# A change to a kernel

A Trainium2 kernel in raw Bass. Each change is traced through the code before it is run; then its result is given, and at the end why.

## The inputs

From the reference program:

~~~python
D_MODEL = 1024
BATCH = 1
SEQ = 512
DEPTH = 2
DEC_BATCH = 8
DEC_SEQ = 4
PAST_LEN = 256
PAGE_SIZE = 128
N_EVEN = (DEPTH + 1) // 2
N_ODD = DEPTH // 2
A_WIDTH = D_MODEL // 4
A_KERNEL = 3
DIL_GROUPS = ((128, 1), (512, 4), (2048, 16))
N_GROUPS_B = len(DIL_GROUPS)
HEADS_PER_GROUP = 4
HEAD_DIM = 64
B_QKV = N_GROUPS_B * HEADS_PER_GROUP * HEAD_DIM
B_OUT = HEADS_PER_GROUP * HEAD_DIM
IN_COLS = 3 * A_WIDTH + 3 * B_QKV
MIX_OUT = A_WIDTH + B_OUT
C_WIDTH = D_MODEL
C_KERNEL = 31
N_EXPERT_GROUPS = 4
EXPERTS_PER_GROUP = 8
N_EXPERTS = N_EXPERT_GROUPS * EXPERTS_PER_GROUP
TOP_K_IN_GROUP = 2
D_EXPERT = D_MODEL // 4
RMS_EPS = 1e-6
LN_EPS = 1e-5
NEG_INF = -1e30
kernel_name = "hybrid_shortconv_dilated_conformer_hmoe_step"
~~~

The reference program's inputs, by name, type and shape:

~~~text
x_prompt: float32 [1, 512, 1024]
x_sample: float32 [8, 4, 1024]
state_shortconv: float32 [1, 8, 2, 256]
cache_kv_w128: float32 [1, 8, 128, 2, 4, 64]
cache_kv_w512: float32 [1, 8, 256, 2, 4, 64]
cache_kv_w2048: float32 [1, 8, 256, 2, 4, 64]
state_conformer: float32 [1, 8, 30, 1024]
g_mix: float32 [2, 1024]
g_ffn: float32 [2, 1024]
g_final: float32 [1024]
w_in: float32 [1, 1024, 3072]
conv_a_w: float32 [1, 3, 256]
w_out: float32 [1, 512, 1024]
w_pw1: float32 [1, 1024, 2048]
b_pw1: float32 [1, 2048]
dw_w: float32 [1, 31, 1024]
dw_b: float32 [1, 1024]
ln_g: float32 [1, 1024]
ln_b: float32 [1, 1024]
w_pw2: float32 [1, 1024, 1024]
b_pw2: float32 [1, 1024]
w_router_group: float32 [2, 1024, 4]
b_router_group: float32 [2, 4]
w_router_expert: float32 [2, 1024, 32]
b_router_expert: float32 [2, 32]
w_gate: float32 [2, 32, 1024, 256]
w_up: float32 [2, 32, 1024, 256]
w_down: float32 [2, 32, 256, 1024]
~~~

## The kernel

This version passes the check below. Parts that the changes do not touch are left out, as marked.

~~~python
from contextlib import ExitStack
import concourse.bass as bass
import numpy as np
from concourse import mybir
F32 = mybir.dt.float32
BF16 = mybir.dt.bfloat16
I32 = mybir.dt.int32
ALU = mybir.AluOpType
ACT = mybir.ActivationFunctionType
AX = mybir.AxisListType
P = 128
D = 1024
KD = D // P
SEQ = 512
DEC_B, DEC_T = 8, 4
SAMPLES = DEC_B * DEC_T
TOK = SEQ + SAMPLES
TILES = 5
HALF = TOK // 2
ROWS = [P, P, P, P, SAMPLES]
# ... lines 21 to 24 left out
EXPERTS = 32
EGROUPS = 4
JOB = 64
ASSIGNED = 2 * TOK
MORE = (ASSIGNED - 1) // JOB
SLOT = 6144
SLOTS = 4
# ... lines 32 to 37 stand in the diff
KOFF = [0, 128, 384]
CACHED = 448
KV = 2 * CACHED + 4 * 256
C_ID, C_TRI, C_MEAN = 0, 128, 256
# ... lines 42 to 49 left out
V_BP1, V_DWB, V_LNG, V_LNB, V_CA, V_DW = 48, 64, 72, 80, 88, 94
V_RB = V_DW + KD * CK
V_RW = V_RB + 72
V_END = V_RW + 2 * KD * 64
# ... lines 54 to 58 left out
A_YT = A_U + 2 * 514 + 2 * 48
# ... lines 60 to 70 left out
B_U = KD * TOK
B_US = B_U + KD * UP
B_C = B_US + KD * DEC_B * US
B_SIG = B_C + KD * TOK
B_WIN = B_SIG + 2 * TOK
B_STD = B_WIN + SAMPLES * CK
B_ROW = B_STD + TOK
# ... lines 78 to 93 left out
def program(nc, x_in, w_mix0, kv_in, w_out, w_pw1, w_pw2, w_moe, smalls, consts, masks, rows, st_a, st_c,
            y_out, k_out, v_out, ua_p_out, ua_s_out, uc_p_out, uc_s_out):
    ctx = ExitStack()
    with ctx:
        def sb(name, shape, dt=F32):
            return ctx.enter_context(nc.sbuf_tensor(name, shape, dt))
        def sem(name):
            return ctx.enter_context(nc.semaphore(name))
        xn_dram = nc.dram_tensor("normed_rows", (TOK, D), F32, kind="Internal").ap()
        ys_dram = nc.dram_tensor("expert_outputs", ((EXPERTS + MORE) * JOB, D), F32, kind="Internal").ap()
        ring = sb("ring", [P, SLOTS, SLOT])
        X = sb("X", [P, TILES, D])
        cst = sb("cst", [P, C_END])
        sv = sb("sv", [P, V_END])
        ar = sb("ar", [P, ARENA])
# ... lines 109 to 119 left out
        def view(off, n, pat=None, parts=P, **dims):
            a = ar[0:parts, off:off + n]
            return a.rearrange(pat, **dims) if pat else a
# ... lines 123 to 131 left out
        dense_w = [sem(f"dense_w{c}") for c in range(4)]
        later_w = [sem(f"later_w{c}") for c in range(3)]
        wout_w = sem("wout_w")
        state_a_in = sem("state_a_in")
        state_c_in = sem("state_c_in")
        row_in = sem("row_in")
        zeros_made = sem("zeros_made")
        zeros_out = sem("zeros_out")
        outs_done = sem("outs_done")
# ... lines 141 to 146 left out
        xn_ready = sem("xn_ready")
        turned = sem("turned")
        hT_ready = sem("hT_ready")
# ... lines 150 to 172 left out
        o_done = sem("o_done")
        o_kept = sem("o_kept")
        wo_done = sem("wo_done")
        x_updated = sem("x_updated")
# ... lines 177 to 182 stand in the diff
        pe_conv_kept = sem("pe_conv_kept")
        sconv_made = sem("sconv_made")
        sconv_summed = sem("sconv_summed")
        sconv_kept = sem("sconv_kept")
# ... lines 187 to 193 left out
        pw2_done = sem("pw2_done")
        spread_kept = sem("spread_kept")
        y_ready = sem("y_ready")
        class Moe:
            def __init__(self):
# ... lines 199 to 217 left out
                self.w_in = [sem(f"w_in_{u}") for u in range(MSLOTS)]
# ... lines 219 to 223 left out
                self.down_done = sem("down_done")
                self.y_kept = sem("y_kept")
                self.y_out = [sem(f"y_out_{b}") for b in range(3)]
                self.gathered = [sem(f"gathered_{q}") for q in range(2 * TILES)]
                self.all_out = sem("all_out")
                self.combined = sem("combined")
        class Further:
            def __init__(self, n):
                self.ix = sem(f"ex_ix{n}")
                self.rows = sem(f"ex_rows{n}")
# ... lines 234 to 243 left out
        moe, ex = Moe(), [Further(0), Further(1)]
# ... lines 245 to 250 left out
        uS = view(A_U + 2 * 514, 96, "p (m b t) -> p m b t", m=2, b=DEC_B)
        yT = view(A_YT, 4 * TOK, "p (m t) -> p m t", m=4)
        qz = [view(A_QZ, 384, "p (g t) -> p g t", g=3),
              ring[:, 3, R_QZ:R_QZ + 384].rearrange("p (g t) -> p g t", g=3)]
        pT = [view(A_PT, 1280), ring[:, 3, R_PT:R_PT + 1280]]
        qbd = ring[:, 2, R_QBD:R_QBD + 1536].rearrange("p (g r b c) -> p g r b c", g=3, r=2, b=DEC_B)
        ps = ring[:, 2, R_PS:R_PS + 544]
        cu = view(B_U, KD * UP, "p (k t) -> p k t", k=KD)
        cs = view(B_US, KD * DEC_B * US, "p (k b t) -> p k b t", k=KD, b=DEC_B)
# ... lines 260 to 266 stand in the diff
        xt = view(M_XT, D, "p (k t) -> p k t", k=KD)
        sg = view(M_SG, P)
        av = [view(M_ACT + P * b, P) for b in range(2)]
        aT = view(M_AT, P)
        yj = [view(M_Y + 512 * b, 512) for b in range(3)]
        yg = [ring[:, q // 2, 4096 + D * (q % 2):4096 + D * (q % 2) + D] for q in range(8)] + [xg[0], xg[1]]
        xe = view(M_EX, D, parts=JOB)
# ... lines 274 to 276 left out
        def slot(u):
            return ring[:, u, :] if u < SLOTS else view(M_W + SLOT * (u - SLOTS), SLOT)
        def loads_before(n, u):
            return n * len(range(u, EXPERTS, MSLOTS))
        def over_experts(eng, body):
            body(0, True, MSLOTS)
            with eng.Fori(1, EXPERTS // MSLOTS) as it:
# ... lines 284 to 302 left out
        def wait_conv(eng, k):
            eng.wait_ge(sconv_kept, k + 1)
            if k in PE_CONV:
                eng.wait_ge(pe_conv_kept, PE_CONV.index(k) + 1)
            else:
                eng.wait_ge(conv_done, k + 1 - sum(c < k for c in PE_CONV))
# ... lines 309 to 320 left out
        def _(sp):
            sp.dma_start(cst[:, :], consts).then_inc(consts_in, 16)
            sp.dma_start(sv[:, :], smalls).then_inc(smalls_in, 16)
            for i in range(3):
                sp.wait_ge(x_in_done[i], 16)
            sp.dma_start(ring[:, 0, :], w_mix0[0]).then_inc(dense_w[0], 16)
            sp.dma_start(view(A_YT, 6 * P), masks).then_inc(masks_in, 16)
            sp.dma_start(ring[:, 1, :], w_mix0[1]).then_inc(dense_w[1], 16)
            sp.dma_start(ring[:, 2, :], w_mix0[2]).then_inc(dense_w[2], 16)
            sp.wait_ge(zeros_out, 16 * 8)
            sp.dma_start(ring[:, 3, :], w_mix0[3]).then_inc(dense_w[3], 16)
            for c, m in enumerate((6, 12, 17)):
                n = KV * (3 if c < 2 else 2)
                sp.wait_ge(proj_done, m)
                sp.dma_start(ring[:, c, 0:n], kv_in[c, :, 0:n]).then_inc(later_w[c], 16)
# ... lines 336 to 348 stand in the diff
                        sp.wait_ge(pw2_done, TILES)
                    sp.dma_start(ring[:, u, :], w_moe[n, u]).then_inc(moe.w_in[u], 16)
                sp.wait_ge(moe.xn_out, 16 * TILES * (n + 1))
                sp.wait_ge(moe.routers, n + 1)
                for u in range(SLOTS, MSLOTS):
                    sp.dma_start(slot(u), w_moe[n, u]).then_inc(moe.w_in[u], 16)
                def weights(it, jobs):
                    for u in range(jobs):
                        sp.wait_ge(moe.down_done, MSLOTS * it + (EXPERTS * n + u + 1 - MSLOTS))
                        sp.sem_inc(moe.seen, 1)
                        b = (u - 2) % MSLOTS
                        sp.wait_ge(moe.w_in[b], 16 * it + 16 * (loads_before(n, b) + (u >= 2)))
                        sp.dma_start(slot(u), w_moe[n, bass.ds(MSLOTS * it + u, 1), :, :].rearrange(
                            "a p c -> (a p) c")).then_inc(moe.w_in[u], 16)
                with sp.Fori(1, EXPERTS // MSLOTS) as it:
# ... lines 364 to 377 stand in the diff
                sp.dma_start(y_out[P * i:P * i + ROWS[i], :], view(D * i, D, parts=ROWS[i])).then_inc(outs_done, 16)
            sp.wait_ge(outs_done, 16 * (TILES + 7))
        @block.gpsimd
        def _(pool):
            nc.gpsimd.memset(ring[:, 3, 0:D], 0.0).then_inc(zeros_made, 1)
            pool.wait_ge(zeros_made, 1)
            pool.wait_ge(dense_w[1], 16)
            for t in range(8):
                o = EXPERTS * JOB + P * t
                pool.dma_start(ys_dram[o:o + P, :], ring[:, 3, 0:D]).then_inc(zeros_out, 16)
# ... lines 388 to 391 left out
            nc.gpsimd.memset(ring[:, 2, R_QBD:R_QBD + 1536], 0.0).then_inc(pool_link, 1)
            pool.wait_ge(pool_link, 2)
            made = 0
            for g in range(GROUPS):
                for r in range(2):
                    for hh in range(2):
                        for bb in range(2):
                            src = qkT[64 * hh:64 * hh + 64, 2 * g + r, SEQ:TOK].rearrange(
# ... lines 400 to 403 left out
                            nc.gpsimd.tensor_copy(dst, src).then_inc(qbd_made, 1)
# ... lines 405 to 420 left out
            def experts(n):
# ... lines 422 to 432 left out
                def further_rows(it, u):
# ... lines 434 to 437 left out
                    with pool.If(chunks > 0):
                        before = count(1)
                        with pool.Fori(0, chunks) as c:
# ... lines 441 to 446 left out
                            pool.indirect_dma_start(xe, None, xn_dram, bass.IndirectOffsetOnAxis(ixe[0:JOB, 0:1], 0)
                                                    ).then_inc(ex[n].rows, 16)
# ... lines 449 to 461 left out
                pool.wait_ge(moe.all_out, n + 1)
                for q in range(2 * TILES):
                    i, k = q // 2, q % 2
                    pool.indirect_dma_start(
                        yg[q][0:ROWS[i], :], None, ys_dram,
                        bass.IndirectOffsetOnAxis(ix[0:ROWS[i], i, k:k + 1], 0)).then_inc(moe.gathered[q], 16)
# ... lines 468 to 474 stand in the diff
                    pool.wait_ge(sconv_summed, c - 1)
                rows_ = cs[:, c, :, :]
                windows = bass.AP(rows_.tensor, rows_.offset, [rows_.ap[0], [US, DEC_B], [1, DEC_T], [1, CK]])
                taps = sv[:, V_DW + CK * c:V_DW + CK * c + CK]
                nc.gpsimd.tensor_tensor(win[c % 2], windows, bcast(taps[:, None, None, :], [P, DEC_B, DEC_T, CK]), ALU.mult
# ... lines 480 to 482 left out
        def _(act):
            for i in range(TILES):
                act.dma_start(X[0:ROWS[i], i, :], x_in[P * i:P * i + ROWS[i], :]).then_inc(x_in_done[i], 16)
            links = [0]
            def link(ins):
                links[0] += 1
                ins.then_inc(act_link, 1)
                act.wait_ge(act_link, links[0])
            def norm(call):
                act.wait_ge(stats_set, 1)
                xn = xn_of(call)
                for s, i in tiles_of(call):
                    r = ROWS[i]
                    if call % 2 and s == 0:
                        act.wait_ge(pw2_done if call == 3 else wo_done, 1)
# ... lines 498 to 506 left out
                    nc.scalar.activation(stat[0:r, 1, i:i + 1], stat[0:r, 0, i:i + 1], ACT.Sqrt, scale=1.0 / D,
                                         bias=eps[0:r, 0:1]).then_inc(root_ready, 1)
                    if call < 4:
                        act.wait_ge(inv_ready, TILES * call + s + 1)
                        nc.scalar.activation(xn[0:r, i, :], X[0:r, i, :], ACT.Copy,
                                             scale=stat[0:r, 2, i:i + 1]).then_inc(xn_ready, 1)
                    if call % 2:
                        act.wait_ge(xn_ready, TILES * call + s + 1)
                        act.dma_start(xn_dram[P * i:P * i + r, :], xn[0:r, i, :]).then_inc(moe.xn_out, 16)
            norm(0)
            for m in range(23):
                b = 2 * (m % 3)
                if m == 20:
                    act.wait_ge(ss_max, 1)
                    nc.scalar.activation(ps, ps, ACT.Exp, bias=vec[:, 0:1], accum_out=vec[:, 1:2]).then_inc(ss_exp, 1)
# ... lines 522 to 538 left out
                nc.scalar.activation(dst.rearrange("p (h t) -> p h t", h=2), psum[:, b:b + 2, 0:HALF],
                                     ACT.Copy, scale=SCALE if m < 6 else 1.0).then_inc(proj_kept, 1)
                if m == 11:
                    act.wait_ge(proj_kept, 12)
                    act.dma_start(k_out, qkT[:, 6:12, :]).then_inc(outs_done, 16)
                if m == 17:
                    act.wait_ge(proj_kept, 17)
                    act.dma_start(v_out[0:SEQ, :].rearrange("(i p) c -> p i c", p=P), vS[:, 0:4, :]
                                  ).then_inc(outs_done, 16)
                    act.dma_start(v_out[SEQ:TOK, :], vS[0:SAMPLES, 4, :]).then_inc(outs_done, 16)
            act.wait_ge(u_made, 6)
            act.dma_start(ua_p_out, uP[:, :, SEQ:SEQ + 2]).then_inc(outs_done, 16)
            act.dma_start(ua_s_out, uS[:, :, :, 4:6]).then_inc(outs_done, 16)
# ... lines 552 to 586 left out
            def experts(n):
# ... lines 588 to 598 left out
                def silu(it, u, first):
                    act.wait_ge(moe.gu_done, MSLOTS * it + (EXPERTS * n + u + 1))
                    if not first or u:
                        act.wait_ge(moe.act_ready, MSLOTS * it + (EXPERTS * n + u))
                    nc.scalar.activation(sg, psum[:, u % 2, 0:P], ACT.Silu).then_inc(moe.sg_ready, 1)
                def store(job, y, done):
                    rows = ys_dram.rearrange("(j r) c -> j r c", r=JOB)[bass.ds(job, 1), :, :].rearrange(
                        "a r c -> (a r) c")
                    for q in range(2):
                        act.dma_start(rows[:, 512 * q:512 * q + 512], y[64 * q:64 * q + 64, :]).then_inc(done, 16)
                def keep_y(it, u, first):
                    b = u % 3
                    act.wait_ge(moe.down_done, MSLOTS * it + (EXPERTS * n + u + 1))
# ... lines 612 to 614 left out
                    act.wait_ge(moe.y_kept, MSLOTS * it + (EXPERTS * n + u + 1))
# ... lines 616 to 642 left out
                if n == 1:
                    act.dma_start(gfin, rows[1:2, :].to_broadcast([P, D])).then_inc(row_in, 16)
# ... lines 645 to 647 left out
                                               for o in (EXPERTS - 1, 2 * EXPERTS - 1))
                act.wait_ge(ex[n].out, 32 * (before_last + further_chunks) + 1)
                act.sem_inc(moe.all_out, 1)
            act.wait_ge(outs_done, 16 * 5)
# ... lines 652 to 658 stand in the diff
                nc.scalar.activation(out, out, ACT.Identity, bias=sv[:, V_DWB + c:V_DWB + c + 1]
                                     ).then_inc(sconv_kept, 1)
            def keep_pe_conv(n):
                c = PE_CONV[n]
# ... lines 663 to 668 stand in the diff
                b = 2 * ((2 * c) % 3)
                act.wait_ge(z_done, 2 * c + 1)
                if c >= 2:
# ... lines 672 to 690 stand in the diff
                nc.scalar.activation(sq[:, k, :], cT[:, k, :], ACT.Square).then_inc(squared, 1)
            act.wait_ge(var_done, 1)
            nc.scalar.activation(std.rearrange("p (h t) -> p h t", h=2), psum[:, 4:6, 0:HALF], ACT.Sqrt,
                                 bias=eps[:, 1:2]).then_inc(std_ready, 1)
            for k in range(KD):
                act.wait_ge(scaled, k + 1)
                nc.scalar.activation(cT[:, k, :], cT[:, k, :], ACT.Silu, scale=sv[:, V_LNG + k:V_LNG + k + 1],
                                     bias=sv[:, V_LNB + k:V_LNB + k + 1]).then_inc(swish_done, 1)
            act.wait_ge(outs_done, 16 * 7)
# ... lines 700 to 703 left out
        def _(dve):
            links = [0]
            def link(ins):
                links[0] += 1
                ins.then_inc(dve_link, 1)
                dve.wait_ge(dve_link, links[0])
# ... lines 710 to 716 left out
            def norm(call, update):
# ... lines 718 to 722 left out
                for s in range(TILES + 1):
# ... lines 724 to 732 left out
                    if s:
                        t = order[s - 1]
                        r = ROWS[t]
                        for h in range(2):
                            dve.wait_ge(turned, 10 * call + 2 * (s - 1) + h + 1)
                            g = sv[:, V_GAIN + 8 * call + 4 * h:V_GAIN + 8 * call + 4 * h + 4]
                            nc.vector.tensor_tensor(
                                hT[:, 4 * h:4 * h + 4, P * t:P * t + r],
                                psum[:, turn_bank(call, s - 1, h), :].rearrange("p (k t) -> p k t", k=4)[:, :, 0:r],
                                bcast(g[:, :, None], [P, 4, r]), ALU.mult).then_inc(hT_ready, 1)
# ... lines 743 to 746 left out
            for g in (1, 2):
                src = view(A_YT + 2 * P * g, 2 * P)
                o = 3 * P + 4 * P * (g - 1)
                nc.vector.tensor_copy(mb[:, o:o + 3 * P].rearrange("p (j k) -> p j k", j=3),
                                      bcast(src[:, 0:P][:, None, :], [P, 3, P])).then_inc(masks_made, 1)
                nc.vector.tensor_copy(mb[:, o + 3 * P:o + 4 * P], src[:, P:2 * P]).then_inc(masks_made, 1)
            dve.wait_ge(masks_made, 6)
            for c in range(2):
# ... lines 755 to 760 left out
                nc.vector.tensor_tensor(uP[:, c, 2:2 + HALF], psum[:, b, 0:HALF], aIn[:, c, 0:HALF],
                                        ALU.mult).then_inc(u_made, 1)
                nc.vector.tensor_tensor(uP[:, c, 2 + HALF:2 + SEQ], psum[:, b + 1, 0:SEQ - HALF],
                                        aIn[:, c, HALF:SEQ], ALU.mult).then_inc(u_made, 1)
                nc.vector.tensor_tensor(
                    uS[:, c, :, 2:6], psum[:, b + 1, SEQ - HALF:HALF].rearrange("p (b t) -> p b t", b=DEC_B),
                    aIn[:, c, SEQ:TOK].rearrange("p (b t) -> p b t", b=DEC_B), ALU.mult).then_inc(u_made, 1)
# ... lines 768 to 771 left out
            nc.vector.tensor_reduce(vec[:, 0:1], ps, AX.X, ALU.max, negate=True).then_inc(ss_max, 1)
            dve.wait_ge(ss_exp, 1)
            link(nc.vector.reciprocal(vec[:, 2:3], vec[:, 1:2]))
            nc.vector.tensor_scalar(ps, ps, vec[:, 2:3], None, ALU.mult).then_inc(ss_norm, 1)
            dve.wait_ge(u_made, 6)
            dve.wait_ge(proj_kept, 21)
            for c in range(2):
# ... lines 779 to 788 left out
                nc.vector.tensor_tensor(yT[:, c, :], yT[:, c, :], gB[:, c, :], ALU.mult).then_inc(ya_made, 1)
            dve.wait_ge(so_turned, 1)
            for r in range(2):
                for hh in range(2):
                    for bb in range(2):
                        c = P * (2 * bb + r)
                        src = psum[64 * hh:64 * hh + 64, 0, c:c + P].rearrange("p (q c) -> p q c", q=4)
# ... lines 796 to 798 left out
                        nc.vector.tensor_copy(dst, src[:, :, o:o + 4]).then_inc(so_kept, 1)
            def maxima(n):
                dve.wait_ge(s_done, n + 1)
                nc.vector.tensor_reduce(vec[:, 4 + n % 2:5 + n % 2], scores_of(n), AX.X, ALU.max, negate=True
                                        ).then_inc(max_ready, 1)
            def normalise(n):
                sc = view(A_SC + 1280 * (n % 2), P * len(key_tiles(n)))
                dve.wait_ge(exp_done, n + 1)
                link(nc.vector.reciprocal(vec[:, 8 + n % 2:9 + n % 2], vec[:, 6 + n % 2:7 + n % 2]))
                nc.vector.tensor_scalar(sc, sc, vec[:, 8 + n % 2:9 + n % 2], None, ALU.mult).then_inc(p_ready, 1)
            maxima(0)
            for n in range(16):
                normalise(n)
                if n < 15:
                    maxima(n + 1)
            def add_from_psum(call, done):
# ... lines 815 to 820 stand in the diff
                                                ).then_inc(x_updated, 1)
                        return
                    dve.wait_ge(done, s + 1)
                    nc.vector.tensor_tensor(X[0:r, i, :], X[0:r, i, :],
                                            psum[0:r, b:b + 2, :].rearrange("p b c -> p (b c)"), ALU.add
                                            ).then_inc(x_updated, 1)
                return update
            def combine(n):
                def update(i):
                    r = ROWS[i]
                    for k in range(2):
                        q = 2 * i + k
                        dve.wait_ge(moe.gathered[q], 16 * (n + 1))
                        if k:
                            dve.wait_ge(moe.combined, TILES * n + i + 1)
                        nc.vector.scalar_tensor_tensor(out=X[0:r, i, :], in0=yg[q][0:r, :],
                                                       scalar=cw[0:r, i, k:k + 1], in1=X[0:r, i, :],
# ... lines 838 to 840 left out
            def experts(n):
# ... lines 842 to 961 left out
                def keep_rows(pair, first=False):
# ... lines 963 to 965 left out
                    for h in range(2):
                        g = sv[:, V_GPK + 8 * n + 4 * h:V_GPK + 8 * n + 4 * h + 4]
                        nc.vector.tensor_tensor(
                            xt[:, 4 * h:4 * h + 4, :],
                            psum[:, 3 + 4 * h, :].rearrange("p (k t) -> p k t", k=4),
                            bcast(g[:, :, None], [P, 4, P]), ALU.mult).then_inc(moe.rows_kept, 1)
                keep_rows(0, True)
                def gate_up(it, u, first):
                    dve.wait_ge(moe.sg_ready, MSLOTS * it + (EXPERTS * n + u + 1))
                    if not first or u >= 2:
                        dve.wait_ge(moe.at_done, MSLOTS * it + (EXPERTS * n + u - 1))
                    nc.vector.tensor_tensor(av[u % 2], sg, psum[:, u % 2, P:2 * P], ALU.mult
                                            ).then_inc(moe.act_ready, 1)
                def keep_at(it, u, first):
                    dve.wait_ge(moe.at_done, MSLOTS * it + (EXPERTS * n + u + 1))
                    if not first or u:
                        dve.wait_ge(moe.down_done, MSLOTS * it + (EXPERTS * n + u))
                    nc.vector.tensor_copy(aT, psum[:, 2, 0:P]).then_inc(moe.at_kept, 1)
                def further(it, u):
# ... lines 985 to 988 left out
                    with dve.If(chunks > 0):
                        before = count(1)
                        with dve.Fori(0, chunks) as c:
                            dve.wait_ge(ex[n].turned, before + c + 2)
                            nc.vector.tensor_tensor(
                                xeT, psum[:, 7, :].rearrange("p (k t) -> p k t", k=KD),
                                bcast(sv[:, V_GPK + 8 * n:V_GPK + 8 * n + 8][:, :, None], [P, KD, JOB]), ALU.mult
                                ).then_inc(ex[n].turns_kept, 1)
                            dve.wait_ge(ex[n].sg, before + c + 1)
                            nc.vector.tensor_tensor(ave, sge, psum[:, 6, P:2 * P], ALU.mult).then_inc(ex[n].act, 1)
                            dve.wait_ge(ex[n].at, before + c + 1)
                            nc.vector.tensor_copy(aTe, psum[:, 7, 0:P]).then_inc(ex[n].atk, 1)
                def body(it, first, jobs):
                    for u in range(jobs + 1):
                        if u < jobs:
                            gate_up(it, u, first)
                        if u % 2 and jobs == MSLOTS:
                            keep_rows(3 * it + (u // 2 + 1))
                        if u:
                            keep_at(it, u - 1, first)
                            further(it, u - 1)
                over_experts(dve, body)
            dve.wait_ge(outs_done, 16 * 5)
# ... lines 1012 to 1022 stand in the diff
                dve.wait_ge(z_done, 2 * c + 2)
                dve.wait_ge(sig_ready, c + 1)
                if c == 0:
                    dve.wait_ge(pool_link, 3)
                    dve.wait_ge(state_c_in, 16)
                s = sigm[:, c % 2, :]
                link(nc.vector.scalar_tensor_tensor(out=cu[:, c, CK - 1:CK - 1 + HALF], in0=psum[:, b, 0:HALF],
                                                    scalar=ba, in1=s[:, 0:HALF], op0=ALU.add, op1=ALU.mult))
                link(nc.vector.scalar_tensor_tensor(out=cu[:, c, CK - 1 + HALF:UP], in0=psum[:, b + 1, 0:SEQ - HALF],
                                                    scalar=ba, in1=s[:, HALF:SEQ], op0=ALU.add, op1=ALU.mult))
                nc.vector.scalar_tensor_tensor(
                    out=cs[:, c, :, CK - 1:US], in1=s[:, SEQ:TOK].rearrange("p (b t) -> p b t", b=DEC_B),
                    in0=psum[:, b + 1, SEQ - HALF:HALF].rearrange("p (b t) -> p b t", b=DEC_B),
                    scalar=ba, op0=ALU.add, op1=ALU.mult).then_inc(u_ready, 1)
# ... lines 1037 to 1050 stand in the diff
            def sample_sums(c):
                dve.wait_ge(sconv_made, c + 1)
                nc.vector.tensor_reduce(cT[:, c, SEQ:TOK].rearrange("p (b t) -> p b t", b=DEC_B), win[c % 2],
                                        AX.X, ALU.add).then_inc(sconv_summed, 1)
# ... lines 1055 to 1062 left out
            for k in range(KD):
                wait_conv(dve, k)
                nc.vector.tensor_tensor(cT[:, k, :].rearrange("p (h t) -> p h t", h=2),
                                        cT[:, k, :].rearrange("p (h t) -> p h t", h=2),
                                        psum[:, 2:4, 0:HALF], ALU.subtract).then_inc(centred, 1)
            dve.wait_ge(std_ready, 1)
            link(nc.vector.reciprocal(std, std))
            dve.wait_ge(centred, KD)
# ... lines 1071 to 1076 stand in the diff
            update = combine(1)
            update(0)
            for i in range(TILES):
                r = ROWS[i]
# ... lines 1081 to 1083 left out
                link(nc.vector.reciprocal(stat[0:r, 2, i:i + 1], stat[0:r, 1, i:i + 1]))
                nc.vector.scalar_tensor_tensor(out=view(D * i, D, parts=r), in0=X[0:r, i, :],
                                               scalar=stat[0:r, 2, i:i + 1], in1=gfin[0:r, :],
                                               op0=ALU.mult, op1=ALU.mult).then_inc(y_ready, 1)
        @block.tensor
        def _(pe):
            mm, tr = nc.tensor.matmul, nc.tensor.transpose
            pe.wait_ge(consts_in, 16)
            def turn(call, s):
                i = tiles_of(call)[s][1]
                r = ROWS[i]
                pe.wait_ge(xn_ready, TILES * call + s + 1)
                for h in range(2):
                    back = 1 if call % 2 else 2
                    if s >= back:
                        pe.wait_ge(hT_ready, 10 * call + 2 * (s - back) + h + 1)
# ... lines 1100 to 1109 left out
            pe.wait_ge(hT_ready, 10)
            hT = hT_of(0)
            def sample_scores():
                pe.wait_ge(proj_kept, 17)
                pe.wait_ge(qbd_made, 24)
                for c in range(3):
                    pe.wait_ge(later_w[c], 16)
# ... lines 1117 to 1132 left out
            for m in range(23):
# ... lines 1134 to 1137 left out
                if m in (0, 6, 12, 17):
                    pe.wait_ge(dense_w[chunk], 16)
# ... lines 1140 to 1238 left out
            def project(call, src, blocks, weights, done):
                for s, i in tiles_of(call):
                    r, b = ROWS[i], 2 * (s % 3)
                    if s >= 3:
                        pe.wait_ge(x_updated, TILES * (call - 1) + s - 2)
                    if s == 0:
                        for k in range(blocks):
                            if call == 3:
                                pe.wait_ge(swish_done, k + 1)
                            for q in range(4):
                                t = mm(psum[32 * q:32 * q + 32, b, 0:256], src[:, k, SEQ:TOK],
                                       weights(k, q // 2)[:, 256 * (q % 2):256 * (q % 2) + 256],
                                       start=k == 0, stop=k == blocks - 1, tile_position=(0, 32 * q))
                    for h in range(2 if s else 0):
                        for k in range(blocks):
                            t = mm(psum[0:r, b + h, :], src[:, k, P * i:P * i + r], weights(k, h),
                                   start=k == 0, stop=k == blocks - 1)
                    t.then_inc(done, 1)
                    if s:
                        turn(call, s - 1)
                turn(call, TILES - 1)
                pe.wait_ge(hT_ready, 10 * (call + 1))
# ... lines 1261 to 1265 left out
            def experts(n):
# ... lines 1267 to 1297 left out
                def turn_rows(it, v, first=False):
                    pe.wait_ge(moe.rows_in[v % 3], 16 * it + 16 * (n * len(range(v % 3, 16, 3)) + v // 3 + 1))
                    if not first:
                        pe.wait_ge(moe.rows_kept, MSLOTS * it + (2 * v + 32 * n))
# ... lines 1302 to 1306 left out
                def gate_up(it, u, first):
                    pe.wait_ge(moe.w_in[u], 16 * it + (16 * loads_before(n, u) + 16))
                    pe.wait_ge(moe.rows_kept, MSLOTS * it + (EXPERTS * n + 2 * (u // 2) + 2))
                    if not first or u >= 2:
                        pe.wait_ge(moe.act_ready, MSLOTS * it + (EXPERTS * n + u - 1))
# ... lines 1312 to 1318 left out
                def further(it, u, last):
# ... lines 1320 to 1324 left out
                    with pe.If(chunks > 0):
                        before = count(1)
                        with pe.Fori(0, chunks) as c:
                            pe.wait_ge(moe.rows_kept, MSLOTS * it + (EXPERTS * n + 2 * min(u // 2 + 2, last)))
                            pe.wait_ge(ex[n].rows, 16 * (before + c) + 16)
# ... lines 1330 to 1350 left out
                def turn_act(it, u, first):
                    pe.wait_ge(moe.act_ready, MSLOTS * it + (EXPERTS * n + u + 1))
                    if not first or u:
                        pe.wait_ge(moe.at_kept, MSLOTS * it + (EXPERTS * n + u))
                    tr(psum[:, 2, 0:P], av[u % 2], ident).then_inc(moe.at_done, 1)
                def down(it, u, first):
                    pe.wait_ge(moe.at_kept, MSLOTS * it + (EXPERTS * n + u + 1))
                    if not first or u >= 2:
                        pe.wait_ge(moe.y_kept, MSLOTS * it + (EXPERTS * n + u - 1))
# ... lines 1360 to 1364 left out
                    t.then_inc(moe.down_done, 1)
# ... lines 1366 to 1382 left out
            pe.wait_ge(hT_ready, 30)
            hT2 = hT_of(2)
            def conv(n):
                c = PE_CONV[n]
                pe.wait_ge(u_ready, c + 1)
                pe.wait_ge(diag_made, CK * (n + 1))
                for j in range(CK):
                    t = mm(psum[:, 6 + n, :], diag(n, j), cu[:, c, j:j + SEQ], start=j == 0, stop=j == CK - 1)
                t.then_inc(pe_conv_done, 1)
            for m in range(2 * KD):
                if m == 12:
                    conv(0)
                c, gate = m // 2, m % 2 == 0
# ... lines 1396 to 1408 stand in the diff
                        t = mm(psum[:, b + h, 0:HALF], w[:, k, o:o + P], hT2[:, k, HALF * h:HALF * h + HALF],
                               start=k == 0, stop=k == KD - 1)
                t.then_inc(z_done, 1)
            conv(1)
            pe.wait_ge(u_ready, KD)
            for k in range(KD):
                wait_conv(pe, k)
                for h in range(2):
                    t = mm(psum[:, 2 + h, 0:HALF], mean_of, cT[:, k, HALF * h:HALF * h + HALF], start=k == 0,
# ... lines 1418 to 1421 left out
                for h in range(2):
                    t = mm(psum[:, 4 + h, 0:HALF], mean_of, hT2[:, k, HALF * h:HALF * h + HALF], start=k == 0,
                           stop=k == KD - 1)
            t.then_inc(var_done, 1)
# ... lines 1426 to 1432 stand in the diff
    p = np.arange(P)
    c[:, C_ID:C_ID + P] = np.eye(P)
    c[:, C_TRI:C_TRI + P] = p[:, None] < p[None, :]
    c[:, C_MEAN:C_MEAN + P] = 1.0 / D
    neg = np.float32(NEG)
    b, i = p // 16, p % 4
    cols = np.arange(CACHED)
    ok = np.zeros((P, CACHED + 96), bool)
# ... lines 1441 to 1443 left out
    new = np.arange(32)
# ... lines 1445 to 1448 left out
    c[:, C_SM:C_SM + 544] = np.where(ok, 0, neg)
# ... lines 1450 to 1467 left out
    return np.concatenate([np.where(o, 0, NEG) for o in ok], 1).astype(np.float32)
# ... lines 1469 to 1471 left out
def kernel(**inputs):
# ... lines 1473 to 1475 left out
    cat, con = np.concatenate, np.ascontiguousarray
    arrays = {}
# ... lines 1478 to 1500 left out
    moe = np.empty((2, EXPERTS, P, SLOT), np.float32)
# ... lines 1502 to 1506 left out
    arrays["w_moe"] = moe
    def col(v):
        return v.reshape(-1, P).T
    def spread(v):
        return np.broadcast_to(v.reshape(1, -1), (P, v.size))
    router = [cat([a["w_router_group"][n], a["w_router_expert"][n], np.zeros((D, 28), np.float32)], 1)
              for n in range(2)]
    arrays["smalls"] = con(cat(
        [col(a["g_mix"][0]), col(a["g_ffn"][0]), col(a["g_mix"][1]), col(a["g_ffn"][1]),
         a["g_ffn"][0].reshape(P, KD), a["g_ffn"][1].reshape(P, KD), col(a["b_pw1"][0]), col(a["dw_b"][0]),
         col(a["ln_g"][0]), col(a["ln_b"][0]),
         a["conv_a_w"][0].reshape(3, 2, P).transpose(2, 1, 0).reshape(P, 6),
         a["dw_w"][0].reshape(CK, KD, P).transpose(2, 1, 0).reshape(P, KD * CK)]
        + [spread(cat([a["b_router_group"][n], a["b_router_expert"][n]])) for n in range(2)]
        + [blocks_of(r) for r in router], 1))
    arrays["consts"] = constants()
# ... lines 1523 to 1531 stand in the diff
    program(nc, *args)
    r = run_bass_kernel_spmd(nc, [arrays], core_ids=[0]).results[0]
    y, k, v, ua_p, ua_s, uc_p, uc_s = (np.asarray(r["out_" + n]) for n in outs)
    kv = np.stack([k.transpose(2, 1, 0).reshape(TOK, 3, 4, HD), v.reshape(TOK, 3, 4, HD)], 1)
    prompt, new = kv[0:SEQ], kv[SEQ:].reshape(DEC_B, DEC_T, 2, 3, 4, HD)
    p_kv = [con(prompt[SEQ - n:, :, g])[None, None] for g, n in enumerate((128, SEQ, SEQ))]
    s_kv = [con(new[:, :, :, g])[None] for g in range(3)]
    return (y[0:SEQ].reshape(1, SEQ, D), y[SEQ:].reshape(DEC_B, DEC_T, D),
# ... lines 1540 to 1543 stand in the diff
~~~

## The check

Each version is built for the chip and then run in the instruction-level simulator with its race detector on. The run must end, and the outputs must be finite and agree with the reference within bounds. A version can fail by a data race, a semaphore race, a deadlock, NaN or inf, wrong values, a read of memory that it has not written, or a refusal by the build. The simulator fills memory that was never written with NaN and refuses most reads of bytes that still belong to an earlier tile.

## Change 1, to the kernel above

~~~diff
--- before.py
+++ after.py
@@ -32,6 +32,8 @@
 MSLOTS = SLOTS + 2
 CK = 31
 PE_CONV = (1, 4)
+DVE_CONV = tuple(c for c in range(KD) if c not in PE_CONV)
+PW1_SLOT = (2, 3, 0, 1)
 UP = SEQ + CK - 1
 US = DEC_T + CK - 1
 KEYS = [128, 256, 64]
@@ -177,6 +179,7 @@
         z_done = sem("z_done")
         sig_ready = sem("sig_ready")
         u_ready = sem("u_ready")
+        tap0_made = sem("tap0_made")
         conv_done = sem("conv_done")
         diag_made = sem("diag_made")
         pe_conv_done = sem("pe_conv_done")
@@ -260,7 +263,7 @@
         cT = view(B_C, KD * TOK, "p (k t) -> p k t", k=KD)
         sigm = view(B_SIG, 2 * TOK, "p (h t) -> p h t", h=2)
         std = view(B_STD, TOK)
-        brow = view(B_ROW, D)
+        brow = view(B_SIG, D)
         win = [view(o, SAMPLES * CK, "p (b i j) -> p b i j", b=DEC_B, i=DEC_T) for o in (B_WIN, B_ROW)]
         gfin = view(M_GF, D)
         xg = [view(M_G + D * v, D) for v in range(3)]
@@ -336,13 +339,13 @@
             sp.wait_ge(proj_done, 23)
             sp.dma_start(ring[:, 3, 0:4096], w_out).then_inc(wout_w, 16)
             def experts(n):
-                for u in (2, 0, 1, 3) if n == 0 else (2, 3, 0, 1):
+                for u in (2, 0, 1, 3) if n == 0 else (0, 1, 2, 3):
                     if n == 0:
                         if u < 3:
                             sp.wait_ge(so_done, 1)
                         else:
                             sp.wait_ge(wo_done, TILES)
-                    elif u >= 2:
+                    elif u < 2:
                         sp.wait_ge(z_done, 2 * KD)
                         sp.wait_ge(pe_conv_done, len(PE_CONV))
                     else:
@@ -364,14 +367,17 @@
                     weights(it, MSLOTS)
                 weights(EXPERTS // MSLOTS, EXPERTS % MSLOTS)
             experts(0)
-            sp.wait_ge(moe.all_out, 1)
             for c in range(4):
-                if c == 0:
-                    sp.wait_ge(moe.gathered[2 * TILES - 1], 16)
-                sp.dma_start(ring[:, c, 0:4096], w_pw1[c]).then_inc(dense_w[c], 16)
+                sp.wait_ge(moe.down_done, EXPERTS - MSLOTS + (PW1_SLOT[c] - EXPERTS) % MSLOTS + 1)
+                sp.dma_start(ring[:, PW1_SLOT[c], 0:4096], w_pw1[c]).then_inc(dense_w[c], 16)
+            sp.wait_ge(hT_ready, 30)
+            sp.dma_start(cs[:, :, :, :], st_c).then_inc(state_c_in, 16)
             for c in range(2):
                 sp.wait_ge(z_done, 4 * (c + 1))
-                sp.dma_start(ring[:, c, 0:4096], w_pw2[c]).then_inc(later_w[c], 16)
+                sp.dma_start(ring[:, PW1_SLOT[c], 0:4096], w_pw2[c]).then_inc(later_w[c], 16)
+            sp.wait_ge(u_ready, KD)
+            sp.dma_start(uc_p_out, cu[:, :, SEQ:UP]).then_inc(outs_done, 16)
+            sp.dma_start(uc_s_out, cs[:, :, :, :]).then_inc(outs_done, 16)
             experts(1)
             for i in range(TILES):
                 sp.wait_ge(y_ready, i + 1)
@@ -468,7 +474,6 @@
             experts(0)
             pool.wait_ge(hT_ready, 30)
             nc.gpsimd.memset(cu[:, :, 0:CK - 1], 0.0).then_inc(pool_link, 1)
-            pool.dma_start(cs[:, :, :, 0:CK - 1], st_c).then_inc(state_c_in, 16)
             for c in range(KD):
                 pool.wait_ge(u_ready, c + 1)
                 if c >= 2:
@@ -652,7 +657,6 @@
             norm(1)
             experts(0)
             norm(2)
-            act.dma_start(brow, rows[0:1, :].to_broadcast([P, D])).then_inc(row_in, 16)
             def keep_sconv(c):
                 act.wait_ge(sconv_summed, c + 1)
                 out = cT[:, c, SEQ:TOK]
@@ -663,6 +667,11 @@
                 act.wait_ge(pe_conv_done, n + 1)
                 nc.scalar.activation(cT[:, c, 0:SEQ], psum[:, 6 + n, :], ACT.Identity,
                                      bias=sv[:, V_DWB + c:V_DWB + c + 1]).then_inc(pe_conv_kept, 1)
+            def first_tap(c):
+                act.wait_ge(u_ready, c + 1)
+                nc.scalar.activation(cT[:, c, 0:SEQ], cu[:, c, 0:SEQ], ACT.Identity,
+                                     scale=sv[:, V_DW + CK * c:V_DW + CK * c + 1],
+                                     bias=sv[:, V_DWB + c:V_DWB + c + 1]).then_inc(tap0_made, 1)
             for c in range(KD):
                 if c == 6:
                     keep_pe_conv(0)
@@ -672,19 +681,21 @@
                     act.wait_ge(u_ready, c - 1)
                 nc.scalar.activation(sigm[:, c % 2, :].rearrange("p (h t) -> p h t", h=2), psum[:, b:b + 2, 0:HALF],
                                      ACT.Sigmoid, bias=sv[:, V_BP1 + 8 + c:V_BP1 + 9 + c]).then_inc(sig_ready, 1)
+                if c == 0:
+                    first_tap(c)
                 if c < 2:
                     for j in range(CK):
                         o = V_DW + CK * PE_CONV[c] + j
                         nc.scalar.activation(diag(c, j), ident, ACT.Copy, scale=sv[:, o:o + 1]).then_inc(diag_made, 1)
                 else:
                     keep_sconv(c - 2)
+                if c in DVE_CONV[1:]:
+                    first_tap(c)
+            act.wait_ge(u_ready, KD)
+            act.dma_start(brow, rows[0:1, :].to_broadcast([P, D])).then_inc(row_in, 16)
             keep_sconv(6)
             keep_pe_conv(1)
             keep_sconv(7)
-            act.wait_ge(u_ready, KD)
-            act.wait_ge(state_c_in, 16)
-            act.dma_start(uc_p_out, cu[:, :, SEQ:UP]).then_inc(outs_done, 16)
-            act.dma_start(uc_s_out, cs[:, :, :, DEC_T:US]).then_inc(outs_done, 16)
             sq = hT_of(2)
             for k in range(KD):
                 act.wait_ge(centred, k + 1)
@@ -815,6 +826,8 @@
                 def update(i):
                     s = (i + 1) % TILES
                     r, b = ROWS[i], 2 * (s % 3)
+                    if call == 3:
+                        link(nc.vector.tensor_tensor(X[0:r, i, :], X[0:r, i, :], brow[0:r, :], ALU.add))
                     if s == 0:
                         dve.wait_ge(spread_kept, call // 2 + 1)
                         nc.vector.tensor_tensor(X[0:r, i, :], X[0:r, i, :], xn_of(call)[0:r, i, :], ALU.add
@@ -1012,11 +1025,6 @@
             norm(1, add_from_psum(1, wo_done))
             experts(0)
             norm(2, combine(0))
-            dve.wait_ge(xn_ready, 3 * TILES)
-            dve.wait_ge(row_in, 16)
-            for i in range(TILES):
-                r = ROWS[i]
-                link(nc.vector.tensor_tensor(X[0:r, i, :], X[0:r, i, :], brow[0:r, :], ALU.add))
             def glu(c):
                 b = 2 * ((2 * c + 1) % 3)
                 ba = sv[:, V_BP1 + c:V_BP1 + c + 1]
@@ -1037,14 +1045,12 @@
             def conv(c):
                 dve.wait_ge(u_ready, c + 1)
                 out = cT[:, c, 0:SEQ]
-                for j in range(CK):
+                dve.wait_ge(tap0_made, DVE_CONV.index(c) + 1)
+                for j in range(1, CK):
                     w = sv[:, V_DW + CK * c + j:V_DW + CK * c + j + 1]
                     src = cu[:, c, j:j + SEQ]
-                    if j == 0:
-                        t = nc.vector.tensor_scalar(out, src, w, sv[:, V_DWB + c:V_DWB + c + 1], ALU.mult, ALU.add)
-                    else:
-                        t = nc.vector.scalar_tensor_tensor(out=out, in0=src, scalar=w, in1=out,
-                                                           op0=ALU.mult, op1=ALU.add)
+                    t = nc.vector.scalar_tensor_tensor(out=out, in0=src, scalar=w, in1=out,
+                                                       op0=ALU.mult, op1=ALU.add)
                     if j < CK - 1:
                         link(t)
                 t.then_inc(conv_done, 1)
@@ -1071,6 +1077,7 @@
             for k in range(KD):
                 nc.vector.tensor_tensor(cT[:, k, :], cT[:, k, :], std, ALU.mult).then_inc(scaled, 1)
             dve.wait_ge(outs_done, 16 * 7)
+            dve.wait_ge(row_in, 16)
             norm(3, add_from_psum(3, pw2_done))
             experts(1)
             dve.wait_ge(row_in, 32)
@@ -1396,13 +1403,14 @@
                 b = 2 * (m % 3)
                 if m % 4 == 0:
                     pe.wait_ge(dense_w[m // 4], 32)
+                slot1 = PW1_SLOT[m // 4]
                 if m >= 3:
                     p = m - 3
                     if p % 2 == 0:
                         pe.wait_ge(sig_ready, p // 2 + 1)
                     else:
                         pe.wait_ge(u_ready, p // 2 + 1)
-                w = ring[:, m // 4, 0:4096].rearrange("p (k c) -> p k c", k=KD)
+                w = ring[:, slot1, 0:4096].rearrange("p (k c) -> p k c", k=KD)
                 o = (256 if gate else 0) + P * (c % 2)
                 for h in range(2):
                     for k in range(KD):
@@ -1426,7 +1434,7 @@
             stay_warm(10, 6)
             for c in range(2):
                 pe.wait_ge(later_w[c], 32)
-            project(3, cT, KD, lambda k, h: ring[:, h, 512 * k:512 * k + 512], pw2_done)
+            project(3, cT, KD, lambda k, h: ring[:, PW1_SLOT[h], 512 * k:512 * k + 512], pw2_done)
             experts(1)
 def constants():
     c = np.zeros((P, C_END), np.float32)
@@ -1523,9 +1531,10 @@
     arrays["masks"] = prompt_masks()
     arrays["rows"] = np.stack([a["b_pw2"][0], a["g_final"]])
     arrays["st_a"] = con(a["state_shortconv"][0].reshape(DEC_B, 2, 2, P).transpose(3, 2, 0, 1))
-    arrays["st_c"] = con(a["state_conformer"][0].reshape(DEC_B, CK - 1, KD, P).transpose(3, 2, 0, 1))
+    arrays["st_c"] = np.pad(a["state_conformer"][0].reshape(DEC_B, CK - 1, KD, P).transpose(3, 2, 0, 1),
+                            ((0, 0), (0, 0), (0, 0), (0, DEC_T)))
     outs = {"y": (TOK, D), "k": (P, 6, TOK), "v": (TOK, 768), "ua_p": (P, 2, 2), "ua_s": (P, 2, DEC_B, 2),
-            "uc_p": (P, KD, CK - 1), "uc_s": (P, KD, DEC_B, CK - 1)}
+            "uc_p": (P, KD, CK - 1), "uc_s": (P, KD, DEC_B, US)}
     nc = bacc.Bacc("TRN2", target_bir_lowering=False, num_devices=1)
     args = [nc.dram_tensor(n, v.shape, F32, kind="ExternalInput").ap() for n, v in arrays.items()]
     args += [nc.dram_tensor("out_" + n, s, F32, kind="ExternalOutput").ap() for n, s in outs.items()]
@@ -1540,4 +1549,4 @@
             con(ua_p.transpose(2, 1, 0)).reshape(1, 1, 2, 256), *p_kv,
             con(uc_p.transpose(2, 1, 0)).reshape(1, 1, CK - 1, D),
             con(ua_s.transpose(2, 3, 1, 0)).reshape(1, DEC_B, 2, 256), *s_kv,
-            con(uc_s.transpose(2, 3, 1, 0)).reshape(1, DEC_B, CK - 1, D))
+            con(uc_s[..., DEC_T:].transpose(2, 3, 1, 0)).reshape(1, DEC_B, CK - 1, D))
~~~

### Trace

1. The hunks, in order.
 - Constants: `DVE_CONV` = (0,2,3,5,6,7), `PW1_SLOT` = (2,3,0,1).
 - New semaphore `tap0_made`.
 - `brow` moves from `B_ROW` to `B_SIG`.
 - SP: order and waits of the `experts(1)` slot loads.
 - SP: pw1 loads by `PW1_SLOT` on `moe.down_done`; the `st_c` load; pw2 slots; the two `uc` stores.
 - Pool loses the `st_c` load.
 - ACT: `brow` load moved, `first_tap` added, `uc` stores removed.
 - DVE: `brow` add moved into `update` for call 3; block after `norm(2)` removed; `conv` starts at tap 1; `row_in` wait moved.
 - PE: slot index in pw1 and pw2 reads.
 - Host: `st_c` padded to 34 columns, `uc_s` 34 wide and sliced.

2. Early pw1 loads. The wait is `EXPERTS - MSLOTS + (PW1_SLOT[c] - EXPERTS) % MSLOTS + 1`, with 32 and 6.
 - Slot 2: (-30)%6 = 0, value 27. Last user of slot 2 is expert 26 (2,8,14,20,26), the 27th. Correct.
 - Slot 3: 1, value 28, expert 27. Slot 0: 4, value 31, expert 30. Slot 1: 5, value 32, expert 31. All exact.
 The values rise, so the SP queue does not block itself. `t.then_inc(moe.down_done, 1)` is on a matmul, and the Trainium skill's TensorE page states that matmuls start and complete in program order, so earlier gate/up reads are finished too.

3. Does a further-chunk matmul read the slot after its `down_done`? The PE body order is left out. The in-loop refill waits for `MSLOTS * it + (EXPERTS * n + u + 1 - MSLOTS)`, the down of precisely the expert that held the slot, so the rule is what steady refills need as well; the order of the last two bodies cannot be read. This stays a small open point.

4. The removed `gathered` wait: gathers write `yg[q]` at columns 4096 to 6143 of slots 0 to 3 for q = 0 to 7, and `xg[0]` and `xg[1]` in `ar` for the last two, while pw1 writes `0:4096`. No byte is shared, so pw1 may land during the gathers.

5. pw1 reads. PE waits `dense_w[m // 4]` at 32 and reads `ring[:, slot1, 0:4096]`. For m=0..3 that is slot 2 with w_pw1[0]; m=15 gives slot 1 with w_pw1[3]. The first 16 on each semaphore came from w_mix0, already waited for by PE. Names and bytes match.

6. pw2. `z_done` 4 frees slot 2 (m=0..3), `z_done` 8 frees slot 3 (m=4..7). w_pw2[0] and [1] go there; `project(3)` reads `ring[:, PW1_SLOT[h], ...]` after `later_w` 32. Consistent.

7. `experts(1)` loads. Slots 0 and 1 hold w_pw1[2], [3], read up to m=15; their load waits `z_done` 16 and `pe_conv_done` 2. Slots 2 and 3 hold pw2 and wait `pw2_done` 5. The place of `diag` is left out, but `pw2_done` follows both convs in PE program order, so both branches cover it wherever it lies in the ring.

8. `st_c`. SP waits `hT_ready` 30, so `combine(0)` and every turn of norm 2 are past, and writes all 34 columns. DVE writes columns 30:34 in `glu`; would the padding zeros overwrite them? `glu(0)` waits `state_c_in` 16 first, and later c follow on DVE. Pool reads the windows after `u_ready`, hence after that wait too. `pool_link` 3 still comes from the cu memset.

9. `uc` stores on SP wait `u_ready` 8, so cu and cs are final. The count stays 5+2 = 7 and 7+5 at the end. They are issued after DVE passed `outs_done` 80, so the 80 waits are not met by them early. Reuse of cu/cs is held by `outs_done` 112 on ACT and DVE; SP's slot 4 and 5 loads wait for `moe.xn_out`, which follows ACT's wait. Host shape (P,8,8,34) matches the AP, and `uc_s[..., DEC_T:]` keeps columns 4..33, the former `DEC_T:US`.

10. `brow`. It needs 1024 columns; `sigm` has 2·544 = 1088, so it stops before `B_WIN`. ACT issues the DMA after `u_ready` 8, when DVE has done the last sigm read (the first two ops are linked, the third carries the increment). The old `B_ROW` place is `win[1]`, so the move is required for a load this late.
 Is `brow` overwritten before its reads in norm 3? `std` is at `B_STD`, beyond. `B_SIG` begins at 4352+4336+2176+4352 = 15216, directly after cT, which PE still reads in `project(3)`. `xn_of(3)` and `hT_of(3)` are left out; 10864 columns lie below cT, enough for 5120+4352, and the `outs_done` waits on ACT and DVE fit reuse of cu and cs. Their exact offsets are not visible.

11. The bias add. DVE waits `row_in` 16 before `norm(3)`. The second `row_in` increment (gfin) is issued in ACT's `experts(1)`, after ACT's norm 3, which needs DVE's updates, so 16 is met only by brow. Each X tile gets brow once, `link` waits for it, then the PSUM or spread add follows. Both SBUF inputs start at partition 0.
 The dropped `xn_ready` 15 wait: ACT's norm 2 reads of X precede `xn_ready`, then PE's `turned`, then DVE's `hT_ready`; DVE is already behind them.

12. `first_tap`. ACT Identity with `[P,1]` scale and bias computes `w0*cu + b`, the old j=0. It waits `u_ready` c+1 and increments once per c in order 0,2,3,5,6,7. `conv(c)` waits `DVE_CONV.index(c) + 1`: conv(0) 1, conv(3) 3, conv(7) 6. Then j=1 reads `out`, so the write is seen. `keep_sconv` writes only SEQ:TOK.

13. Deadlock? ACT iteration c: sigmoid c, `keep_sconv(c-2)`, `first_tap(c)`. The tap needs `glu(c)`, which needs `z_done` 2c+2 and sigmoid c. PE's m=2c+1 waits `sig_ready` c; m=2c waits `u_ready` c-1. Both are earlier events.
 First trip: sigmoid 0, glu(0), tap 0, then diag. Middle, c=3: sigmoid 3, `keep_sconv(1)`, glu(3), tap 3. c=6: `keep_pe_conv(0)` needs conv(0) on PE, placed before m=12, needing `u_ready` 2 and `diag_made` 31, long met. Last, c=7: tap 7, then the tail.

14. One order would be harmful: DVE running `conv(c)` before `sample_sums(c-2)`, since tap c follows `keep_sconv(c-2)`. The calling loop is left out. If `glu(c+1)` runs ahead of `conv(c)`, sigmoid c+1 already lies behind both `keep_sconv(c-2)` and, now, tap c, so conv(c) finds its tap done. With sums of c or c-1 after conv(c) there is no cycle either. A lag of two closes one.

15. Weighing. Every printed wait covers its access. The riskiest new access is brow in the sigm bytes, closed by `act.wait_ge(u_ready, KD)` and `dve.wait_ge(row_in, 16)`. What remains are hidden lines: the DVE conv loop order (a hang), the offsets of `xn_of(3)`/`hT_of(3)` and the further-chunk order (data races). None is shown to fail; the forecast is a pass.

Verdict before the run: it passes the check (chance of passing: 80 in 100).

### Result

The version passed the check. It also gave the right result on a Trainium2 chip.

## Why change 1 passed

A near version failed with a data race:

~~~text
RaceCondition: Single-core race (core 0)
WRITE(ar) without proper synchronization with prior op WRITE(ar) that updates row_in to 16, but this WRITE only waited on row_in >= 0. The prior op is SDMA packets on HWDGE queue of Activation (qActDynamicHW) engines 0,1,2,3,4,5,6,7,8,9,10,11,12,13,14,15 (#79 on engine 0).
Prior Instruction I-3542 : ACT DMACopy out=[dt.float32@ar_set+17840:[[19968, 128], [1, 1024]]] in=[dt.float32@rows_set:[[0, 128], [1, 1024]]] queue=qActDynamicHW mode=Copy oob_is_err=True cce_op=AluOpType.bypass single_packet=False ant_dge_precooked=True  update:S[row_in]+=16
[cut]
~~~

From that version to this one:

~~~diff
--- before.py
+++ after.py
@@ -264,5 +264,5 @@
         sigm = view(B_SIG, 2 * TOK, "p (h t) -> p h t", h=2)
         std = view(B_STD, TOK)
-        brow = view(B_ROW, D)
+        brow = view(B_SIG, D)
         win = [view(o, SAMPLES * CK, "p (b i j) -> p b i j", b=DEC_B, i=DEC_T) for o in (B_WIN, B_ROW)]
         gfin = view(M_GF, D)
@@ -658,5 +658,4 @@
             experts(0)
             norm(2)
-            act.dma_start(brow, rows[0:1, :].to_broadcast([P, D])).then_inc(row_in, 16)
             def keep_sconv(c):
                 act.wait_ge(sconv_summed, c + 1)
@@ -693,4 +692,6 @@
                 if c in DVE_CONV[1:]:
                     first_tap(c)
+            act.wait_ge(u_ready, KD)
+            act.dma_start(brow, rows[0:1, :].to_broadcast([P, D])).then_inc(row_in, 16)
             keep_sconv(6)
             keep_pe_conv(1)
~~~

The place most easily broken is the bias row `brow`. Its load used to be fenced because DVE ran `dve.wait_ge(row_in, 16)` and the linked adds before any `glu`. Pool's window products wait on `u_ready`, which `glu` raises, so they came after both the load and its reads. This change moves the wait and the adds to call 3, and that fence is gone.

Recounted, `B_SIG` is 15216, `B_WIN` 16304, `B_STD` 17296 and `B_ROW` 17840. The near version kept `brow` at `B_ROW`, the address `ar_set+17840` in the message, and issued the load right after `norm(2)`. `win[1]` covers 992 columns from 17840. The racing write is likely Pool's first product into `win[1]`, at c = 1; the message cuts its name. It waited on `row_in >= 0`, so nothing ordered it after the DMA.

In the passing version `brow` covers 15216 to 16239, inside `sigm` and below both windows. ACT issues the load after `act.wait_ge(u_ready, KD)`, when every `sigm` read has completed, and DVE waits `row_in` at 16 before the adds.

The rule, from the message: a write over a DMA's destination needs proper synchronization with that DMA, such as a wait that covers its increment. Placing the load late while leaving it at `B_ROW` is not run.

The trace in hindsight. Step 10 decided it: it sized `brow` against `sigm` (1024 of 1088), named `win[1]` as the tenant of the old place, and quoted the wait that frees `sigm`. Step 11 closed the read side. Steps 3, 10 and 14 rested on left-out lines: the further-chunk order, the offsets of `xn_of(3)` and `hT_of(3)`, and the order of DVE's conv loop. The pass settles for the simulated run that the conv loop closes no cycle and that no race was reported from the other two; the chip run gave the right result but shows no ordering.

To carry over. When a wait on a DMA's semaphore is moved later, list every other writer of the DMA's destination, aliased views included, that the old wait ordered indirectly. Then check that the new place and issue point of the load order each of them.
